# A change to a kernel

A Trainium2 kernel in raw Bass. Each change is traced through the code before it is run; then its result is given, and at the end why.

## The inputs

From the reference program:

~~~python
D_MODEL = 1024
BATCH = 1
SEQ = 512
DEPTH = 2
CTX_LEN = 256
GRID_W = 64
HEAD_DIM = 64
N_GROUPS = 4
GROUP_HEADS = D_MODEL // (N_GROUPS * HEAD_DIM)
GW = GROUP_HEADS * HEAD_DIM
D_MIX = N_GROUPS * GW
DIFF_HALF = HEAD_DIM // 2
Q_BLOCK = 128
ROPE_BASE = 10000.0
DECAY_LORA = 64
ICLR_LORA = 64
GATE_LORA = 128
RWKV_GN_EPS = 64e-5
RWKV_COLS = 3 * GW + 2 * DECAY_LORA + 2 * ICLR_LORA + GATE_LORA
GDN_CONV = 3
GDN_CHUNK = 64
GDN_COLS = 4 * GW + 4 * GROUP_HEADS
WIN_H = 8
WIN_W = 16
ATTN_COLS = 3 * GW
IN_COLS = ATTN_COLS + RWKV_COLS + GDN_COLS + ATTN_COLS
PEER_HEADS = 8
PEER_KEYS = 128
PEER_EXPERTS = PEER_KEYS * PEER_KEYS
PEER_QDIM = 256
PEER_HALF = PEER_QDIM // 2
PEER_TOPK = 16
PEER_BLOCK = 128
DN_ALPHA = (2 * DEPTH) ** 0.25
DN_BETA = (8 * DEPTH) ** -0.25
LN_EPS = 1e-5
kernel_name = 'hybrid_diffusion_parallel_groups_peer'
F32 = jnp.float32
~~~

The reference program's inputs, by name, type and shape:

~~~text
x: float32 [1, 512, 1024]
c: float32 [1, 1024]
ctx: float32 [1, 256, 1024]
c_ctx: float32 [1024]
w_ada: float32 [2, 1024, 6144]
b_ada: float32 [2, 6144]
w_in: float32 [2, 1024, 3728]
w_out: float32 [2, 1024, 1024]
ln_mix_g: float32 [2, 1024]
ln_mix_b: float32 [2, 1024]
ln_ffn_g: float32 [2, 1024]
ln_ffn_b: float32 [2, 1024]
diff_lam: float32 [2, 4, 32]
diff_norm_g: float32 [2, 64]
rwkv_mu: float32 [2, 2, 1152]
rwkv_w0: float32 [2, 2, 256]
rwkv_w2: float32 [2, 2, 64, 256]
rwkv_a0: float32 [2, 2, 256]
rwkv_a2: float32 [2, 2, 64, 256]
rwkv_g2: float32 [2, 128, 256]
rwkv_kk: float32 [2, 256]
rwkv_ka: float32 [2, 256]
rwkv_rk: float32 [2, 4, 64]
rwkv_ln_g: float32 [2, 256]
rwkv_ln_b: float32 [2, 256]
gdn_conv: float32 [2, 3, 768]
gdn_a_log: float32 [2, 2, 4]
gdn_dt_bias: float32 [2, 2, 4]
gdn_norm_g: float32 [2, 64]
nat_rpb: float32 [2, 4, 15, 31]
peer_wq: float32 [2, 1024, 2048]
peer_keys: float32 [2, 8, 2, 128, 128]
peer_u: float32 [2, 16384, 1024]
peer_v: float32 [2, 16384, 1024]
~~~

## The kernel

This version passes the check below. Parts that the changes do not touch are left out, as marked.

~~~python
from contextlib import ExitStack, contextmanager
import numpy as np
import concourse.bass as bass
import concourse.mybir as mybir
F32 = mybir.dt.float32
U32 = mybir.dt.uint32
ALU = mybir.AluOpType
ACT = mybir.ActivationFunctionType
X = mybir.AxisListType.X
P = 128
D = 1024
SEQ = 512
CTX = 256
TOK = CTX + SEQ
TILES = TOK // P
CTX_TILES = CTX // P
DEPTH = 2
# ... lines 18 to 36 left out
C = 64
# ... lines 38 to 43 left out
ALPHA = (2 * DEPTH) ** 0.25
# ... lines 45 to 67 left out
    for part, pos in ((0, t // GRID_W), (1, t % GRID_W)):
# ... lines 69 to 92 left out
def stage(nc, *names, pool_dmas=False):
    with ExitStack() as es:
        sems = [es.enter_context(nc.semaphore(n)) for n in names]
# ... lines 96 to 112 left out
def sbuf(nc, l, name, shape, dt=F32):
    return nc.sbuf_tensor(f"{name}{l}", shape, dt)
# ... lines 115 to 118 left out
    def link(ins):
        count[0] += 1
        ins.then_inc(sem, 1)
        eng.wait_ge(sem, count[0])
        return ins
# ... lines 124 to 126 left out
def over_rows(row, *shape):
    return row.unsqueeze(0).to_broadcast([P] + list(row.shape))
def ln_first(v, link, x, stats, mv, var_ready):
    for k in range(2):
        link(v.bn_stats(stats[:, k, :], x[:, k * 512:(k + 1) * 512]))
    link(v.bn_aggr(mv[:, 0:2], stats[:, :, :].rearrange("p a b -> p (a b)")))
    v.tensor_scalar(mv[:, 2:3], mv[:, 1:2], LN_EPS, None, ALU.add).then_inc(var_ready, 1)
def ln_last(v, link, out, x, mv, std_ready, n):
    v.wait_ge(std_ready, n)
    link(v.reciprocal(mv[:, 4:5], mv[:, 3:4]))
    link(v.tensor_scalar(out, x, mv[:, 0:1], mv[:, 4:5], ALU.subtract, ALU.mult))
# ... lines 138 to 142 left out
def kind_of(i):
    return 1 if i < CTX_TILES else 0
# ... lines 145 to 206 left out
        sb = lambda n, sh: es.enter_context(sbuf(nc, l, n, sh))
# ... lines 208 to 214 left out
        sb = lambda n, sh: es.enter_context(sbuf(nc, l, "qk_" + n, sh))
# ... lines 216 to 287 left out
def attend_stage(nc, l, t, s, b, consts):
    tiles = list(range(CTX_TILES, TILES)) + (list(range(CTX_TILES)) if l + 1 < DEPTH else [])
    pairs = [(i, h) for i in tiles for h in range(HEADS)]
    NX, NT = len(pairs), len(tiles)
# ... lines 292 to 298 left out
        sb = lambda n, sh: es.enter_context(sbuf(nc, l, "at_" + n, sh))
# ... lines 300 to 590 left out
    first, end = col, col + wide
# ... lines 592 to 601 left out
    for tiles in ((0, 1), (2, 3), (4, 5)):
# ... lines 603 to 611 left out
def inflow_stage(nc, l, t, s, consts):
# ... lines 613 to 625 left out
    with ExitStack() as es:
        sb = lambda n, sh: es.enter_context(sbuf(nc, l, "pp_" + n, sh))
# ... lines 628 to 630 left out
        stats, mv = [sb(f"stats{u}", [P, 2, 6]) for u in range(2)], [sb(f"mv{u}", [P, 8]) for u in range(2)]
# ... lines 632 to 656 left out
        with stage(nc, *names, pool_dmas=True) as (block, *sems):
# ... lines 658 to 662 left out
            h_in, w_in, gone = (h0_in, h1_in), (w0_in, w1_in), (gone0, gone1, gone2)
# ... lines 664 to 669 left out
            def _(sp):
                wv = t["w_in"][l].rearrange("(k p) n -> p k n", p=P)
                def load_h(i):
                    if i >= 2:
                        sp.wait_ge(ring_done, norm_job[(i - 2, 1)] + 1)
                    sp.dma_start(h[i % 2][:], s["h"][i]).then_inc(h_in[i % 2], 16)
# ... lines 676 to 705 left out
                loads = [(mu[:, 0], over_rows(t["rwkv_mu"][l, 0])), (mu[:, 2], over_rows(t["rwkv_mu"][l, 1])), (g2[:], t["rwkv_g2"][l]),
# ... lines 707 to 817 left out
            def _(act):
# ... lines 819 to 857 left out
                def sigmoids(i):
# ... lines 859 to 869 left out
                    act.activation(n8[:, 2, :], n8[:, 1, :], ACT.Sqrt).then_inc(groot_ready, 1)
# ... lines 871 to 906 left out
            def _(v):
                link = chained(v, dve_step)
                def norm(i):
                    hh, m = h[i % 2], mv[i % 2]
                    v.wait_ge(h_in[i % 2], 16 * (i // 2 + 1))
# ... lines 912 to 914 left out
                def prepare(i):
# ... lines 916 to 985 left out
                    for d in range(2):
# ... lines 987 to 989 left out
                        last = v.tensor_tensor(quantity(out, d, 3), heads_of(e_in[:, d]), heads_of(r), ALU.mult)
# ... lines 991 to 1001 left out
                    for d in range(2):
                        hs = slice(d * HEADS, (d + 1) * HEADS)
                        for n, (src, by) in enumerate(((gk, bg), (gk, beta), (gk, None), (gq, None), (gq, egc), (gk, egap), (gval, beta))):
                            if by is None:
                                last = v.tensor_copy(quantity(gout, d, n), heads_of(src))
                            else:
                                last = v.tensor_tensor(quantity(gout, d, n), heads_of(src), heads_bc(by[:, hs]), ALU.mult)
# ... lines 1009 to 1030 left out
def load_scans(eng, s, i, dst, landed):
    for k in range(2):
        for d in range(2):
            src = s["scan"][k, d].rearrange("c t g -> (c t) g")[i * P + (0 if d == 0 else 8 * C):i * P + (0 if d == 0 else 8 * C) + P, :]
            eng.dma_start(dst[:, k, d], src).then_inc(landed, 16)
# ... lines 1036 to 1040 left out
def scan_stats(v, link, x, sq, q, part, var_ready):
# ... lines 1042 to 1051 left out
    else:
        link(v.tensor_scalar(q[:, 2, 0:HEADS], q[:, 1, 0:HEADS], 1.0 / HD, GN_EPS, ALU.mult, ALU.add))
        v.tensor_scalar(q[:, 2, HEADS:], q[:, 1, HEADS:], 1.0 / HD, NORM_EPS, ALU.mult, ALU.add).then_inc(var_ready, 1)
def scan_scaled(v, link, x, q, part, lg, lb, gg, rp, gp, y, y_ready):
# ... lines 1056 to 1065 left out
    else:
        link(v.tensor_tensor(y[:, GW:2 * GW], yb, rp[:, 1], ALU.mult))
        v.tensor_tensor(y[:, 2 * GW:3 * GW], yc, gp[:], ALU.mult).then_inc(y_ready, 1)
def chunk_stage(nc, l, t, s, wq, lent, consts):
    first = mix_tiles(l)[0]
# ... lines 1071 to 1074 left out
    with ExitStack() as es:
        sb = lambda n, sh: es.enter_context(sbuf(nc, l, "ch_" + n, sh))
# ... lines 1077 to 1110 left out
        with stage(nc, *names, *[f"nat_in{u}" for u in range(SLOTS_IN)]) as (block, *sems):
            (masks_in, zeroed, diag_ready, dg_done, raw_ready, du_ready, dd_ready, ddm_ready, t_done, t_copied, at_done, at0_ready, at1_ready,
             g_done, g_kept, m_ready, begun0, begun1, flip0_done, flip1_done, xt0_ready, xt1_ready, xy0_done, xy1_done, xy0_ready, xy1_ready,
             z0_done, z1_done, rhs_done, rhs0_ready, rhs1_ready, n_done, nn0_ready, nn1_ready, ds_done, st0_ready, st1_ready,
             o_done, o_ready, dec_ready, dve_step, stored0, stored1, wq_in, y0_in, po_var, po_root, y0_ready, *nat_in) = sems
            begun, flip_done, xt_ready, xy_done, xy_ready, z_done = (begun0, begun1), (flip0_done, flip1_done), (xt0_ready, xt1_ready), (xy0_done, xy1_done), (xy0_ready, xy1_ready), (z0_done, z1_done)
            rhs_ready, nn_ready, st_ready, stored = (rhs0_ready, rhs1_ready), (nn0_ready, nn1_ready), (st0_ready, st1_ready), (stored0, stored1)
# ... lines 1118 to 1121 left out
            def store_output(eng, c, k, b):
                n, back = kept.index(c), 11 - c if c < CTX_CHUNKS else 23 - c
                for d, place in ((0, c), (1, back)):
                    eng.dma_start(s["scan"][k, d, place].rearrange("t (a b e) -> b t a e", a=2, b=2)[b],
                                  half(oo[n % 2], b)[:, k, 2 * d:2 * d + 2]).then_inc(stored[n % 2], 16)
            def chunk_used(eng, c):
                eng.wait_ge(ds_done, 2 * c + 2)
                if c in kept:
                    eng.wait_ge(o_done, kept.index(c) + 1)
            @block.sync
            def _(sp):
# ... lines 1133 to 1145 left out
                def store(c):
                    if c not in kept:
                        return
                    sp.wait_ge(o_ready, kept.index(c) + 1)
# ... lines 1150 to 1159 left out
                def load_first():
# ... lines 1161 to 1167 left out
                    for u in range(2):
                        sp.wait_ge(stored[u], 16 * 8 * len([c for n, c in enumerate(kept) if c <= last and n % 2 == u]))
                    load_scans(sp, s, first, first_row["ys"], y0_in)
                    load_factors(sp, s, first, first_row["rp"], first_row["gp"], first_row["y"], y0_in)
                    for dst, src in (("lg", "rwkv_ln_g"), ("lb", "rwkv_ln_b"), ("gg", "gdn_norm_g")):
                        sp.dma_start(first_row[dst], over_rows(t[src][l])).then_inc(y0_in, 16)
# ... lines 1174 to 1182 left out
                sp.wait_ge(y0_in, 16 * 11)
                for u in range(2):
                    sp.wait_ge(stored[u], 16 * 8 * (len(kept) // 2))
# ... lines 1186 to 1199 left out
            def _(pe):
# ... lines 1201 to 1230 left out
                def differences(c):
                    pe.wait_ge(diag_ready, c + 1)
# ... lines 1233 to 1353 left out
            def _(act):
                def keep_turned(c, g):
# ... lines 1356 to 1358 left out
                    act.activation(tp[g][c % 3][:], ps[:, A_BANKS[(0, 2, 0, 2, 1)[g]], 0:len(PAIRS[g])], ACT.Copy).then_inc(t_copied, 1)
                def keep_xy(c, lev):
                    for k in range(2):
                        act.wait_ge(xy_done[k], STEPS * c + lev)
                        act.activation(my[k][:], ps[:, B_BANK[k], 0], ACT.Copy).then_inc(xy_ready[k], 1)
# ... lines 1364 to 1372 left out
                def keep_right(c):
                    act.wait_ge(rhs_done, 2 * c + 1)
                    act.activation(rhs[0][:], ps[:, S_BANK[0], 0], ACT.Copy).then_inc(rhs_ready[0], 1)
                def keep_solution(c):
                    act.wait_ge(n_done, 2 * c + 1)
                    act.activation(nn[0][:], ps[:, S_BANK[0], 0], ACT.Copy, scale=-1.0).then_inc(nn_ready[0], 1)
                def keep_outputs(c):
                    if c in kept:
                        n = kept.index(c)
                        if n >= 2:
                            act.wait_ge(stored[n % 2], 16 * 8 * (n // 2))
                        act.wait_ge(o_done, n + 1)
                        act.activation(oo[n % 2][:], ps[:, O_BANK], ACT.Copy).then_inc(o_ready, 1)
                for d in range(2):
                    load_natural(act, 0, 1, d)
                for it in range(CHUNKS + 2):
# ... lines 1389 to 1415 left out
                    if it == CHUNKS:
                        act.wait_ge(po_var, 1)
                        act.activation(first_row["rr"][:, 3, :], first_row["rr"][:, 2, :], ACT.Sqrt).then_inc(po_root, 1)
# ... lines 1419 to 1422 left out
            def _(v):
# ... lines 1424 to 1426 left out
                def diagonal(c):
# ... lines 1428 to 1430 left out
                    v.tensor_tensor(diag[:], eye_s, gc(c), ALU.mult).then_inc(diag_ready, 1)
# ... lines 1432 to 1499 left out
                def first_stats(part):
                    if part == 0:
                        v.wait_ge(y0_in, 16 * 11)
                    scan_stats(v, link, first_row["ys"], first_row["sq"], first_row["rr"], part, po_var)
                def first_scaled(part):
                    if part == 0:
                        v.wait_ge(po_root, 1)
# ... lines 1507 to 1551 left out
                        begin(a)
                    if B:
                        join(b, 5)
                first_scaled(2)
def post_norm_first(v, link, z, y, gate, stats, mv, var_ready):
# ... lines 1557 to 1568 stand in the diff
        z = [sb(f"z{u}", [P, D]) for u in range(2)]
        y, ys, rp, gp, rr = [[first_row[n], sb(f"{n}1", sh)] for n, sh in
                             (("y", [P, D]), ("ys", [P, 2, 2, GW]), ("rp", [P, 2, GW]), ("gp", [P, GW]), ("rr", [P, 6, 2 * HEADS]))]
        lg, lb, gg, sq = [first_row[n] for n in ("lg", "lb", "gg", "sq")]
        yT = [sb("yT", [P, KT, P])[:], b["tb"][1][:].rearrange("p (k n) -> p k n", k=KT)]
        stats, mv = sb("stats", [P, 2, 6]), sb("mv", [P, 8])
# ... lines 1575 to 1588 stand in the diff
                    if j >= 2:
                        if j > 2:
                            sp.wait_ge(y_ready, j - 2)
                        sp.wait_ge(turn_done, 2 * (j - 1))
                    load_scans(sp, s, tiles[j], ys[j % 2], y_in[j % 2])
# ... lines 1594 to 1611 stand in the diff
                load_y(1)
                for k in range(1, 4):
                    load_w(k)
                load_h(0)
                for dst, src in ((g[:], over_rows(t["ln_mix_g"][l])), (bb[:], over_rows(t["ln_mix_b"][l]))):
                    sp.dma_start(dst, src).then_inc(keys_in, 16)
                sp.dma_start(b["mod"][:], over_rows(s["mods"][l][kind_of(tiles[0]), 3 * D:5 * D]).rearrange("p (a n) -> p a n", a=2)).then_inc(r["q"]["mod_in"], 16)
                for dst, src in ((b["keys"][:], t["keys"][l]), (b["iota"][:], t["k_iota"])):
                    sp.dma_start(dst, src).then_inc(keys_in, 16)
                load_h(1)
                load_y(2)
# ... lines 1623 to 1629 stand in the diff
                store(NT - 1)
                sp.wait_ge(stored, 16 * NT)
            @block.tensor
            def _(pe):
                def turn_y(j):
                    if j:
                        pe.wait_ge(y_ready, j)
                        pe.wait_ge(yT_ready, 2 * j)
                    if j == 2:
                        pe.wait_ge(r["q"]["q_ready"], 2)
                        pe.wait_ge(r["q"]["s_ready"], 2)
                    for h in range(2):
                        for k in range(4):
                            kk = 4 * h + k
                            tr = pe.transpose(ps[:, 4 + h, k * P:(k + 1) * P], y[j % 2][:, kk * P:(kk + 1) * P], consts["ident"][:])
# ... lines 1645 to 1652 stand in the diff
                        for h in range(2):
                            mm = pe.matmul(ps[:, mix_bank(j) + h, :], yT[j % 2][:, k, :], w[:, k, h * 512:(h + 1) * 512], start=(k == 0), stop=(k == KT - 1))
                    mm.then_inc(mix_done, 1)
                turn_y(0)
                mix(0)
# ... lines 1658 to 1660 left out
                pe.wait_ge(keys_in, 64)
# ... lines 1662 to 1671 left out
            def _(act):
                def po_roots(j):
                    act.wait_ge(po_var, j)
                    act.activation(rr[j % 2][:, 3, :], rr[j % 2][:, 2, :], ACT.Sqrt).then_inc(po_root, 1)
                def z_root(j):
                    act.wait_ge(z_var, j + 1)
                    act.activation(mv[:, 3:4], mv[:, 2:3], ACT.Sqrt).then_inc(z_std, 1)
                def turned_y(j):
                    if j >= 2:
                        act.wait_ge(mix_done, j - 1)
# ... lines 1682 to 1687 stand in the diff
                turned_y(1)
                z_root(0)
                route_root(act, r, 0)
                for n in range(2):
                    route_turned(act, r, 0, n)
# ... lines 1693 to 1696 left out
                for q in range(2):
                    route_keep_scores(act, r, 0, q)
                po_roots(3)
                turned_y(2)
# ... lines 1701 to 1716 stand in the diff
                def po_first(j):
                    u = j % 2
                    v.wait_ge(y_in[u], 128 * ((j + 1) // 2))
                    for part in range(4):
                        scan_stats(v, link, ys[u], sq, rr[u], part, po_var)
                def po_last(j):
                    u = j % 2
                    v.wait_ge(po_root, j)
                    for part in range(3):
# ... lines 1726 to 1734 stand in the diff
                    ln_first(v, link, x, stats, mv, z_var)
                def post_last(j):
                    x = z[j % 2]
                    ln_last(v, link, x[:], x[:], mv, z_std, j + 1)
                    if j == 0:
                        v.wait_ge(keys_in, 64)
                    link(v.tensor_tensor(x[:], x[:], g[:], ALU.mult))
                    v.tensor_tensor(x[:], x[:], bb[:], ALU.add).then_inc(z_ready, 1)
                def route_steps(first, last):
                    for n in range(first, last):
                        route_half_step(v, link, r, 0, n, r["q"]["half_slot"])
# ... lines 1746 to 1749 left out
                v.wait_ge(z_ready, 1)
# ... lines 1751 to 1758 left out
                route_steps(0, 8)
                if NT > 4:
                    po_first(4)
                    route_steps(8, 10)
                    po_last(4)
                    route_steps(10, 12)
# ... lines 1765 to 1786 stand in the diff
def top16(v, link, src, spare, vals, inds):
    link(v.max(vals[:, 0:8], src))
    link(v.max_index(inds[:, 0:8], vals[:, 0:8], src))
    link(v.match_replace(out=spare, in_to_replace=vals[:, 0:8], in_values=src, imm_value=-3e38))
# ... lines 1791 to 1798 left out
    sb = lambda n, sh, dt=F32: es.enter_context(sbuf(nc, l, "ro_" + n, sh, dt))
# ... lines 1800 to 1809 left out
def route_turn(pe, r, p):
    b, q, ps, n = r["b"], r["q"], r["ps"], p - r["first"]
    pe.wait_ge(q["tb_ready"], n + 1)
# ... lines 1813 to 1842 left out
def route_root(act, r, p):
    b, q, n = r["b"], r["q"], p - r["first"]
    act.wait_ge(q["var_ready"], n + 1)
    act.activation(b["mv"][:, 3:4], b["mv"][:, 2:3], ACT.Sqrt).then_inc(q["std_ready"], 1)
def route_turned(act, r, p, h):
    b, q, n = r["b"], r["q"], p - r["first"]
    act.wait_ge(q["tr_done"], 2 * n + h + 1)
    act.activation(b["tbT"][:, 4 * h:4 * h + 4, :].rearrange("p k n -> p (k n)"), r["ps"][:, r["tr_banks"][h]], ACT.Copy).then_inc(q["tbT_ready"], 1)
def route_keep_queries(act, r, p, g):
# ... lines 1852 to 1855 left out
    act.activation(b["qT"][:, g % 2].rearrange("p k n -> p (k n)"), r["ps"][:, banks[g % len(banks)]], ACT.Copy).then_inc(q["q_ready"], 1)
def route_keep_scores(act, r, p, g):
# ... lines 1858 to 1861 left out
    act.activation(b["sc"][:, 4 * g:4 * g + 4, :].rearrange("p k n -> p (k n)"), r["ps"][:, banks[g % len(banks)]], ACT.Copy).then_inc(q["s_ready"], 1)
def route_exps(act, r, p, heads=slice(0, PH), ready="gap_ready", done="exp_ready", n=None):
    b, q = r["b"], r["q"]
    act.wait_ge(q[ready], p - r["first"] + 1 if n is None else n)
# ... lines 1866 to 1878 stand in the diff
    link(v.tensor_tensor(x[:], x[:], b["mod"][:, 0, :], ALU.add))
    v.sem_inc(q["tb_ready"], 1)
    v.sem_inc(q["mod_free"], 1)
def route_search(v, link, r, hp):
# ... lines 1883 to 1898 left out
    for x, (op, by) in enumerate(((ALU.logical_shift_right, 4), (ALU.bitwise_and, 15))):
# ... lines 1900 to 1921 left out
    link(v.tensor_scalar(i0[:, hs], i0[:, hs], r["consts"]["layer"][:, 2:3], None, ALU.add))
# ... lines 1923 to 1945 left out
HALF_STEPS = 21
def route_half_step(v, link, r, part, n, slot_ready):
    q, hs = r["q"], HALF_HEADS[part]
    if n < 8:
        v.wait_ge(q[("s_ready", "half_s_kept")[part]], n // 4 + 1)
# ... lines 1951 to 1957 left out
    elif n < 20:
        route_extract(v, link, r, hs, n - 14)
    else:
        route_finish(v, link, r, 0, hs, slot_ready, q["half_exp"], 1)
HALF_QUERY_AT = [1 + j for j in range(8)]
HALF_SCORE_AT = [6, 10]
# ... lines 1964 to 1970 stand in the diff
EXPS_AT = 72 + 5 * 9 // 2 + 1
def peer_stage(nc, l, t, s, b, wq, lent, consts, out):
    tiles = mix_tiles(l)
    NT = len(tiles)
    N = NT * SLOTS
    kind = lambda p: tiles[p] < CTX_TILES
    changes = lambda p: p > 0 and kind(p) != kind(p - 1)
    loads = lambda p: sum(changes(x) for x in range(1, p + 1))
    with ExitStack() as es:
        sb = lambda n, sh, dt=F32: es.enter_context(sbuf(nc, l, "pe_" + n, sh, dt))
        g, bb = lent[:, 1, 0:D], lent[:, 1, D:2 * D]
# ... lines 1982 to 1998 stand in the diff
            def row_here(eng, n):
                eng.wait_ge(row_in[n % RING], 16 * (n // RING + 1))
            @block.gpsimd
            def _(pool):
                for n in range(N):
# ... lines 2004 to 2007 left out
                    if n >= RING:
                        old = n - RING
                        pool.wait_ge(pe_used, old + 1)
                    k = n % SLOTS
                    gather_row(pool, t["peer_uv"], ring[:, n % RING, :], slot[n // SLOTS % 3][:, k:k + 1]).then_inc(row_in[n % RING], 16)
                pool.wait_ge(pe_used, N)
            @block.sync
            def _(sp):
                def route_loads(p):
                    if p >= 2:
# ... lines 2018 to 2023 stand in the diff
                        sp.dma_start(mod[:], over_rows(s["mods"][l][kind_of(tiles[p]), 3 * D:5 * D]).rearrange("p (a n) -> p a n", a=2)).then_inc(mod_in, 16)
# ... lines 2025 to 2030 stand in the diff
                def store(p):
# ... lines 2032 to 2050 stand in the diff
                    p, k = n // SLOTS, n % SLOTS
                    if k == 0 and p >= 2:
                        pe.wait_ge(z_ready, p - 1)
                    pe.wait_ge(diag_ready, n + 1)
                    row_here(pe, n)
# ... lines 2056 to 2058 left out
                    mm.then_inc(pe_used, 1)
# ... lines 2060 to 2070 left out
                for step in range(N):
                    p, k = step // SLOTS, step % SLOTS
                    weigh(step)
                    if p == 0 and k in HALF_QUERY_AT:
                        half_query(HALF_QUERY_AT.index(k))
                    if p == 0 and k in HALF_SCORE_AT:
                        half_scores(HALF_SCORE_AT.index(k))
                    if p + 1 < NT:
                        at = late(p, k)
# ... lines 2080 to 2086 stand in the diff
                        if at in SCORE_AT:
                            route_scores(pe, r, p + 1, SCORE_AT.index(at))
            @block.scalar
            def _(act):
                def root(m, ready, done, n):
                    act.wait_ge(ready, n)
                    act.activation(m[:, 3:4], m[:, 2:3], ACT.Sqrt).then_inc(done, 1)
                def weight(n):
                    p, k = n // SLOTS, n % SLOTS
                    col = slice(k, k + 1)
                    act.wait_ge(dots_done, n + 1)
                    act.activation(wts[p % 2][:, col], raw[p % 2][:, col], ACT.Gelu).then_inc(gelu_done, 1)
                    act.wait_ge(gelu_done, n + 1)
                    act.activation(wts[p % 2][:, col], wts[p % 2][:, col], ACT.Copy, scale=gates[p % 2][:, col]).then_inc(w_ready, 1)
                    act.wait_ge(w_ready, n + 1)
                    if n >= DIAGS:
                        act.wait_ge(pe_used, n - DIAGS + 1)
                    act.activation(diag[:, n % DIAGS, :], consts["ident"][:], ACT.Copy, scale=wts[p % 2][:, col]).then_inc(diag_ready, 1)
                def half_keep_queries(g):
                    act.wait_ge(half_q_done, g + 1)
                    act.activation(b["qT"][:, g].rearrange("p k n -> p (k n)"), ps[:, g], ACT.Copy).then_inc(half_q_kept, 1)
                def half_keep_scores(g):
                    act.wait_ge(half_s_done, g + 1)
                    act.activation(b["sc"][:, 8 + 4 * g:12 + 4 * g, :].rearrange("p k n -> p (k n)"), ps[:, 2 + g], ACT.Copy).then_inc(half_s_kept, 1)
                for step in range(N):
                    p, k = step // SLOTS, step % SLOTS
                    weight(step)
                    if p and k == 6:
                        root(ymv, y_var, y_std, p)
                    if p == 0 and k - 1 in HALF_QUERY_AT[3::4]:
                        half_keep_queries(HALF_QUERY_AT[3::4].index(k - 1))
                    if p == 0 and k - 1 in HALF_SCORE_AT:
                        half_keep_scores(HALF_SCORE_AT.index(k - 1))
                    if p == 0 and k == HALF_EXPS_AT:
# ... lines 2121 to 2130 stand in the diff
                            if p == 0 and at - 1 == SCORE_AT[0]:
                                act.wait_ge(half_slot, 1)
                            route_keep_scores(act, r, p + 1, SCORE_AT.index(at - 1))
                        if at == EXPS_AT:
                            route_exps(act, r, p + 1)
                root(ymv, y_var, y_std, NT)
            @block.vector
            def _(v):
                link = chained(v, dve_step)
                def dot(n):
# ... lines 2141 to 2143 left out
                    v.scalar_tensor_tensor(row, row, 1.0, tb[p % 2][:], ALU.mult, ALU.mult, accum_out=raw[p % 2][:, k:k + 1]).then_inc(dots_done, 1)
                def post(p, part):
                    if part == 0:
                        v.wait_ge(pe_used, SLOTS * (p + 1))
                        v.wait_ge(gate_in, 16 * (1 + loads(p)))
                        link(v.tensor_tensor(y[:], y_of(p), gate[:], ALU.mult))
                    elif part == 1:
                        v.wait_ge(res_in, 16 * (p + 1))
                        link(v.scalar_tensor_tensor(z[:], z[:], ALPHA, y[:], ALU.mult, ALU.add))
                    elif part == 2:
                        ln_first(v, link, z, ystats, ymv, y_var)
                    elif part == 3:
                        ln_last(v, link, z[:], z[:], ymv, y_std, p + 1)
                    elif part == 4:
                        if p == 0:
                            v.wait_ge(const_in, 32)
# ... lines 2160 to 2165 stand in the diff
                    if p and 3 <= k < 6:
                        post(p - 1, k - 3)
# ... lines 2168 to 2176 stand in the diff
                    if p == 0 and k in HALF_AT:
                        route_half_step(v, link, r, 1, HALF_AT[k], half_slot)
                for part in range(6):
                    post(NT - 1, part)
def build(nc, t, out):
    with ExitStack() as es:
        dram = lambda n, s: nc.dram_tensor(n, s, F32, kind="Internal").ap()
        s = {
            "cond": dram("cond_dram", (P, KT, 32)),
            "h": dram("h_dram", (TILES + 1, P, D)),
# ... lines 2187 to 2192 stand in the diff
            "gd": dram("gd_dram", (2 * TILES, 2, 2, 2, C, 7, 2, HD)),
            "gdcol": dram("gdcol_dram", (2 * TILES * 2, 2, 2, C, HEADS)),
            "gdpost": dram("gdpost_dram", (TILES, P, GW)),
            "scan": dram("scan_dram", (2, 2, 24, C, GW)),
        }
        consts = {}
        for name, key in (("ident", "k_ident"), ("sums", "k_sums"), ("rows", "k_rows")):
            ap = t[key]
            consts[name] = es.enter_context(nc.sbuf_tensor("c_" + name, list(ap.shape), F32))
# ... lines 2202 to 2252 left out
~~~

## The check

Each version is built for the chip and then run in the instruction-level simulator with its race detector on. The run must end, and the outputs must be finite and agree with the reference within bounds. A version can fail by a data race, a semaphore race, a deadlock, NaN or inf, wrong values, a read of memory that it has not written, or a refusal by the build. The simulator fills memory that was never written with NaN and refuses most reads of bytes that still belong to an earlier tile.

## Change 1, to the kernel above

~~~diff
--- before.py
+++ after.py
@@ -1557,12 +1557,11 @@
     link(v.tensor_tensor(y, y, gate, ALU.mult))
     link(v.scalar_tensor_tensor(z[:], z[:], ALPHA, y, ALU.mult, ALU.add))
     ln_first(v, link, z, stats, mv, var_ready)
+FIRST_LATE = 2
 def outflow_stage(nc, l, t, s, b, w, wq, lent, consts):
     tiles = mix_tiles(l)
     first_row = first_rows(lent)
     NT = len(tiles)
-    changes = lambda j: j > 0 and (tiles[j] < CTX_TILES) != (tiles[j - 1] < CTX_TILES)
-    loads = lambda j: 1 + sum(changes(x) for x in range(1, j + 1))
     with ExitStack() as es:
         sb = lambda n, sh: es.enter_context(sbuf(nc, l, "mx_" + n, sh))
         g, bb, gate = sb("g", [P, D]), sb("b", [P, D]), lent[:, 1, 2 * D:3 * D]
@@ -1575,14 +1574,14 @@
         ps = es.enter_context(psum(nc, l, "mx_ps", [P, 8, 512]))
         mix_bank = lambda j: (6, 0)[j % 2]
         mixed = lambda j: ps[:, mix_bank(j):mix_bank(j) + 2].rearrange("p a b -> p (a b)")
-        names = ["w0_in", "w1_in", "w2_in", "w3_in", "keys_in", "y0_in", "y1_in", "h0_in", "h1_in", "gate_in", "po_var", "po_root", "y_ready", "turn_done", "yT_ready", "mix_done", "mix_free", "z_var", "z_std",
+        names = ["w0_in", "w1_in", "w2_in", "w3_in", "keys_in", "y0_in", "y1_in", "h0_in", "h1_in", "gate_in", "po_var", "po_root", "y_ready", "turn_done", "yT_ready", "mix_done", "mix_free", "mix_kept", "z_var", "z_std",
                  "z_ready", "stored"]
         with stage(nc, *names, *ROUTE_SEMS) as (block, *sems):
-            (w0_in, w1_in, w2_in, w3_in, keys_in, y0_in, y1_in, h0_in, h1_in, gate_in, po_var, po_root, y_ready, turn_done, yT_ready, mix_done, mix_free, z_var, z_std,
+            (w0_in, w1_in, w2_in, w3_in, keys_in, y0_in, y1_in, h0_in, h1_in, gate_in, po_var, po_root, y_ready, turn_done, yT_ready, mix_done, mix_free, mix_kept, z_var, z_std,
              z_ready, stored, *rs) = sems
             y_in, h_in, w_in = (y0_in, y1_in), (h0_in, h1_in), (w0_in, w1_in, w2_in, w3_in)
             r = {"b": b, "q": dict(zip(ROUTE_SEMS, rs)), "ps": ps, "q_banks": (2, 4), "s_banks": (3, 5), "tr_banks": (4, 5), "wq": wq,
-                 "consts": consts, "first": 0, "tb_from": z[0], "mod_loads": lambda p: 1}
+                 "consts": consts, "first": 0, "tb_from": lambda p: z[0], "mod_loads": lambda p: 1}
             @block.sync
             def _(sp):
                 def load_y(j):
@@ -1594,18 +1593,16 @@
                     if j > 1:
                         load_factors(sp, s, tiles[j], rp[j % 2][:], gp[j % 2][:], y[j % 2], y_in[j % 2])
                 def load_h(j):
-                    if j >= 2:
-                        sp.wait_ge(stored, 16 * (j - 1))
-                    if j == 2:
-                        sp.wait_ge(r["q"]["tb_ready"], 1)
-                    sp.dma_start(z[j % 2][:], s["h"][tiles[j]]).then_inc(h_in[j % 2], 16)
-                    if j == 0 or changes(j):
-                        if j:
-                            sp.wait_ge(z_ready, j)
+                    sp.dma_start(z[j][:], s["h"][tiles[j]]).then_inc(h_in[j], 16)
+                    if j == 0:
                         sp.dma_start(gate[:], over_rows(s["mods"][l][kind_of(tiles[j]), 2 * D:3 * D])).then_inc(gate_in, 16)
                 def store(j):
-                    sp.wait_ge(z_ready, j + 1)
-                    sp.dma_start(s["h"][tiles[j]], z[j % 2][:]).then_inc(stored, 16)
+                    if j < FIRST_LATE:
+                        sp.wait_ge(z_ready, j + 1)
+                        sp.dma_start(s["h"][tiles[j]], z[j][:]).then_inc(stored, 16)
+                    else:
+                        sp.wait_ge(mix_kept, j - FIRST_LATE + 1)
+                        sp.dma_start(s["mix"][tiles[j]], z[j % 2][:]).then_inc(stored, 16)
                 def load_w(k):
                     sp.dma_start(w[:, 2 * k:2 * k + 2], t["w_out"][l].rearrange("(k p) n -> p k n", p=P)[:, 2 * k:2 * k + 2]).then_inc(w_in[k], 16)
                 load_w(0)
@@ -1623,7 +1620,6 @@
                 load_y(3)
                 for j in range(2, NT):
                     store(j - 2)
-                    load_h(j)
                     if j + 2 < NT:
                         load_y(j + 2)
                 store(NT - 2)
@@ -1645,8 +1641,10 @@
                         tr.then_inc(turn_done, 1)
                 def mix(j):
                     pe.wait_ge(yT_ready, 2 * j + 2)
-                    if j >= 2:
+                    if 2 <= j < 2 + FIRST_LATE:
                         pe.wait_ge(mix_free, j - 1)
+                    elif j >= 2:
+                        pe.wait_ge(mix_kept, j - 1 - FIRST_LATE)
                     for k in range(KT):
                         if j == 0 and k % 2 == 0:
                             pe.wait_ge(w_in[k // 2], 16)
@@ -1682,6 +1680,12 @@
                     for h in range(2):
                         act.wait_ge(turn_done, 2 * j + h + 1)
                         act.activation(yT[j % 2][:, 4 * h:4 * h + 4, :].rearrange("p k n -> p (k n)"), ps[:, 4 + h], ACT.Copy).then_inc(yT_ready, 1)
+                def keep_mix(j):
+                    act.wait_ge(mix_done, j + 1)
+                    act.wait_ge(stored, 16 * (j - 1))
+                    if j == 2:
+                        act.wait_ge(r["q"]["tb_ready"], 1)
+                    act.activation(z[j % 2][:], mixed(j), ACT.Copy).then_inc(mix_kept, 1)
                 load_factors(act, s, tiles[1], rp[1][:], gp[1][:], y[1], y_in[1])
                 turned_y(0)
                 po_roots(1)
@@ -1701,16 +1705,18 @@
                 turned_y(3)
                 if NT > 4:
                     po_roots(4)
+                    keep_mix(2)
                     turned_y(4)
                     po_roots(5)
+                    keep_mix(3)
+                    turned_y(5)
                     route_exps(act, r, 0, HALF_HEADS[0], "half_gap", "half_exp", 1)
-                    z_root(2)
-                    turned_y(5)
+                    keep_mix(4)
+                    keep_mix(5)
                 else:
+                    keep_mix(2)
                     route_exps(act, r, 0, HALF_HEADS[0], "half_gap", "half_exp", 1)
-                    z_root(2)
-                for j in range(3, NT):
-                    z_root(j)
+                    keep_mix(3)
             @block.vector
             def _(v):
                 link = chained(v, r["q"]["dve_step"])
@@ -1726,9 +1732,9 @@
                         scan_scaled(v, link, ys[u], rr[u], part, lg, lb, gg, rp[u], gp[u], y[u], y_ready)
                 def post_first(j):
                     v.wait_ge(mix_done, j + 1)
-                    v.wait_ge(gate_in, 16 * loads(j))
-                    v.wait_ge(h_in[j % 2], 16 * (j // 2 + 1))
-                    x = z[j % 2]
+                    v.wait_ge(gate_in, 16)
+                    v.wait_ge(h_in[j], 16)
+                    x = z[j]
                     link(v.tensor_tensor(mixed(j), mixed(j), gate[:], ALU.mult))
                     v.scalar_tensor_tensor(x[:], x[:], ALPHA, mixed(j), ALU.mult, ALU.add).then_inc(mix_free, 1)
                     v.wait_ge(mix_free, j + 1)
@@ -1765,22 +1771,10 @@
                     po_first(5)
                     route_steps(12, 14)
                     po_last(5)
-                    post_first(2)
-                    route_steps(14, 15)
-                    post_last(2)
-                    route_steps(15, 20)
+                    route_steps(14, HALF_STEPS)
                 else:
-                    route_steps(8, 14)
-                    post_first(2)
-                    route_steps(14, 15)
-                    post_last(2)
-                    route_steps(15, 20)
-                for j in range(3, NT):
-                    post_first(j)
-                    if j == 3:
-                        route_steps(20, 21)
-                    post_last(j)
-RING = 8
+                    route_steps(8, HALF_STEPS)
+RING = 6
 DIAGS = 8
 def gather_row(pool, table, dst, index):
     return pool.indirect_dma_start(dst, None, table, bass.IndirectOffsetOnAxis(ap=index, axis=0))
@@ -1866,13 +1860,14 @@
     act.activation(b["ex"][:, heads], b["best"][:, heads], ACT.Exp).then_inc(q[done], 1)
 def route_norm_first(v, link, r, p):
     b, q, n = r["b"], r["q"], p - r["first"]
-    if r["tb_from"] is None:
+    src = r["tb_from"](p)
+    if src is None:
         v.wait_ge(q["tb_in"], 16 * (n + 1))
-    ln_first(v, link, r["tb_from"] or b["tb"][p % 2], b["stats"], b["mv"], q["var_ready"])
+    ln_first(v, link, src or b["tb"][p % 2], b["stats"], b["mv"], q["var_ready"])
 def route_norm_last(v, link, r, p):
     b, q, n = r["b"], r["q"], p - r["first"]
     x = b["tb"][p % 2]
-    ln_last(v, link, x[:], (r["tb_from"] or x)[:], b["mv"], q["std_ready"], n + 1)
+    ln_last(v, link, x[:], (r["tb_from"](p) or x)[:], b["mv"], q["std_ready"], n + 1)
     if r["mod_loads"](p):
         v.wait_ge(q["mod_in"], 16 * r["mod_loads"](p))
     link(v.tensor_tensor(x[:], x[:], b["mod"][:, 1, :], ALU.mult))
@@ -1964,7 +1959,10 @@
 HALF_AT = {8 + 8 * n // 5: n for n in range(HALF_STEPS)}
 HALF_EXPS_AT = 8 + 8 * 13 // 5 + 1
 LATE = 10
-QUERY_AT = [19 + 8 * j // 3 for j in range(16)]
+MIX_AT = (10, 11, 12, 14, 15, 16)
+MIX_ROOT_AT = 13
+NORM_AT = lambda p: (11, 12, 13, 16) if p + 1 < FIRST_LATE else (17, 18, 19, 22)
+QUERY_AT = [25 + 7 * j // 3 for j in range(16)]
 SCORE_AT = [QUERY_AT[4 * g + 3] + 3 for g in range(4)]
 SEARCH_AT = {SCORE_AT[n // 4] + 2 + 2 * (n % 4): n for n in range(16)}
 SEARCH_AT.update({72 + 5 * n // 2: 16 + n for n in range(ROUTE_STEPS - 16)})
@@ -1982,17 +1980,21 @@
         z, y, gate = [lent[:, 0, n * D:(n + 1) * D] for n in range(3)]
         ring, diag = sb("ring", [P, RING, 2 * D]), lent[:, 1, 2 * D:3 * D].rearrange("p (n m) -> p n m", n=DIAGS)
         tb, mod, slot, gates = b["tb"], b["mod"], b["slot"], b["gates"]
+        late_z, late_gate, late_g, late_b = [sb(n, [P, D]) for n in ("late_z", "late_gate", "late_g", "late_b")]
+        late_mv = sb("late_mv", [P, 8])
         raw, wts = [[sb(f"{n}{u}", [P, SLOTS]) for u in range(2)] for n in ("raw", "wts")]
         ystats, ymv = sb("ystats", [P, 2, 6]), sb("ymv", [P, 8])
         ps = es.enter_context(psum(nc, l, "pe_ps", [P, 8, 512]))
         y_bank = lambda p: 4 + 2 * (p % 2)
         y_of = lambda p: ps[:, y_bank(p):y_bank(p) + 2].rearrange("p a b -> p (a b)")
-        names = ["const_in", "dots_done", "pe_used", "gelu_done", "w_ready", "diag_ready", "res_in", "gate_in", "y_var", "y_std", "z_ready", "stored"]
+        names = ["const_in", "dots_done", "pe_used", "gelu_done", "w_ready", "diag_ready", "res_in", "gate_in", "y_var", "y_std", "z_ready", "stored",
+                 "mix_in", "late_in", "late_var", "late_std", "late_ready", "late_stored"]
         with stage(nc, *names, *[f"row_in{k}" for k in range(RING)], *ROUTE_SEMS, pool_dmas=True) as (block, *sems):
             const_in, dots_done, pe_used, gelu_done, w_ready, diag_ready, res_in, gate_in, y_var, y_std, z_ready, stored = sems[:12]
-            row_in, rs = sems[12:12 + RING], sems[12 + RING:]
+            mix_in, late_in, late_var, late_std, late_ready, late_stored = sems[12:18]
+            row_in, rs = sems[18:18 + RING], sems[18 + RING:]
             r = {"b": b, "q": dict(zip(ROUTE_SEMS, rs)), "ps": ps, "q_banks": (0, 1), "s_banks": (2, 3), "tr_banks": (0, 1), "wq": wq,
-                 "consts": consts, "first": 1, "tb_from": None, "mod_loads": loads}
+                 "consts": consts, "first": 1, "tb_from": lambda p: late_z if p >= FIRST_LATE else None, "mod_loads": loads}
             tb_in, mod_in, mod_free, tb_ready, slot_ready, half_slot, dve_step = [r["q"][n] for n in ("tb_in", "mod_in", "mod_free", "tb_ready", "slot_ready", "half_slot", "dve_step")]
             half_q_done, half_q_kept, half_s_done, half_s_kept = [r["q"][n] for n in ("half_q_done", "half_q_kept", "half_s_done", "half_s_kept")]
             late = lambda p, k: k - LATE if p == 0 else k
@@ -2018,6 +2020,10 @@
                         sp.wait_ge(tb_ready, p - 1)
                         sp.wait_ge(dots_done, SLOTS * (p - 1))
                     sp.dma_start(tb[p % 2][:], s["h"][tiles[p]]).then_inc(tb_in, 16)
+                    if p >= FIRST_LATE:
+                        if p > FIRST_LATE:
+                            sp.wait_ge(late_stored, 16 * (p - FIRST_LATE))
+                        sp.dma_start(late_z[:], s["mix"][tiles[p]]).then_inc(mix_in, 16)
                     if changes(p):
                         if p >= 2:
                             sp.wait_ge(mod_free, p - 1)
@@ -2025,6 +2031,8 @@
                 def post_loads(p):
                     if p:
                         sp.wait_ge(stored, 16 * p)
+                    if p >= FIRST_LATE:
+                        sp.wait_ge(late_stored, 16 * (p - FIRST_LATE + 1))
                     sp.dma_start(z[:], s["h"][tiles[p]]).then_inc(res_in, 16)
                     if p == 0 or changes(p):
                         sp.dma_start(gate[:], over_rows(s["mods"][l][kind_of(tiles[p]), 5 * D:6 * D])).then_inc(gate_in, 16)
@@ -2032,19 +2040,27 @@
                     sp.wait_ge(z_ready, p + 1)
                     first = (tiles[p] - CTX_TILES) * P
                     sp.dma_start(s["h"][tiles[p]] if l + 1 < DEPTH else out[first:first + P, :], z[:]).then_inc(stored, 16)
+                def store_late(p):
+                    sp.wait_ge(late_ready, p - FIRST_LATE + 1)
+                    sp.dma_start(s["h"][tiles[p]], late_z[:]).then_inc(late_stored, 16)
                 sp.wait_ge(dots_done, 4)
                 route_loads(1)
                 for dst, src in ((g[:], over_rows(t["ln_ffn_g"][l])), (bb[:], over_rows(t["ln_ffn_b"][l]))):
                     sp.dma_start(dst, src).then_inc(const_in, 16)
                 post_loads(0)
+                for dst, src in ((late_gate, s["mods"][l][kind_of(tiles[FIRST_LATE]), 2 * D:3 * D]), (late_g, t["ln_mix_g"][l]), (late_b, t["ln_mix_b"][l])):
+                    sp.dma_start(dst[:], over_rows(src)).then_inc(late_in, 16)
                 for p in range(NT):
                     if p and p + 1 < NT:
                         route_loads(p + 1)
                     if p:
                         store(p - 1)
                         post_loads(p)
+                        if p + 1 < NT:
+                            store_late(p + 1)
                 store(NT - 1)
                 sp.wait_ge(stored, 16 * NT)
+                sp.wait_ge(late_stored, 16 * (NT - FIRST_LATE))
             @block.tensor
             def _(pe):
                 def weigh(n):
@@ -2080,7 +2096,7 @@
                         if p == 0 and k == 16:
                             pe.wait_ge(half_q_kept, 2)
                             pe.wait_ge(half_s_kept, 2)
-                        if k == 16:
+                        if k == NORM_AT(p)[3]:
                             route_turn(pe, r, p + 1)
                         if at in QUERY_AT:
                             route_query(pe, r, p + 1, QUERY_AT.index(at))
@@ -2121,10 +2137,13 @@
                         route_exps(act, r, 0, HALF_HEADS[1], "half_gap", "half_exp", 1)
                     if p + 1 < NT:
                         at = late(p, k)
-                        if k == 12:
+                        if p + 1 >= FIRST_LATE and k == MIX_ROOT_AT:
+                            act.wait_ge(late_var, p + 2 - FIRST_LATE)
+                            act.activation(late_mv[:, 3:4], late_mv[:, 2:3], ACT.Sqrt).then_inc(late_std, 1)
+                        if k == NORM_AT(p)[1]:
                             route_root(act, r, p + 1)
-                        if k in (17, 18):
-                            route_turned(act, r, p + 1, k - 17)
+                        if k - NORM_AT(p)[3] in (1, 2):
+                            route_turned(act, r, p + 1, k - NORM_AT(p)[3] - 1)
                         if at - 1 in QUERY_AT[3::4]:
                             route_keep_queries(act, r, p + 1, QUERY_AT[3::4].index(at - 1))
                         if at - 1 in SCORE_AT:
@@ -2160,6 +2179,24 @@
                         link(v.tensor_tensor(z[:], z[:], g[:], ALU.mult))
                     else:
                         v.tensor_tensor(z[:], z[:], bb[:], ALU.add).then_inc(z_ready, 1)
+                def mix_post(p, part):
+                    n = p - FIRST_LATE
+                    if part == 0:
+                        v.wait_ge(mix_in, 16 * (n + 1))
+                        v.wait_ge(late_in, 48)
+                        link(v.tensor_tensor(late_z[:], late_z[:], late_gate[:], ALU.mult))
+                    elif part == 1:
+                        v.wait_ge(tb_in, 16 * p)
+                        link(v.scalar_tensor_tensor(late_z[:], tb[p % 2][:], ALPHA, late_z[:], ALU.mult, ALU.add))
+                    elif part == 2:
+                        ln_first(v, link, late_z, ystats, late_mv, late_var)
+                    elif part == 3:
+                        ln_last(v, link, late_z[:], late_z[:], late_mv, late_std, n + 1)
+                    elif part == 4:
+                        link(v.tensor_tensor(late_z[:], late_z[:], late_g[:], ALU.mult))
+                    else:
+                        v.tensor_tensor(late_z[:], late_z[:], late_b[:], ALU.add).then_inc(late_ready, 1)
+                        v.wait_ge(late_ready, n + 1)
                 for step in range(N):
                     p, k = step // SLOTS, step % SLOTS
                     dot(step)
@@ -2168,9 +2205,11 @@
                     if p and 7 <= k < 10:
                         post(p - 1, k - 4)
                     if p + 1 < NT:
-                        if k == 11:
+                        if p + 1 >= FIRST_LATE and k in MIX_AT:
+                            mix_post(p + 1, MIX_AT.index(k))
+                        if k == NORM_AT(p)[0]:
                             route_norm_first(v, link, r, p + 1)
-                        if k == 13:
+                        if k == NORM_AT(p)[2]:
                             route_norm_last(v, link, r, p + 1)
                         if late(p, k) in SEARCH_AT:
                             route_step(v, link, r, p + 1, SEARCH_AT[late(p, k)])
@@ -2187,6 +2226,7 @@
             "mods": [dram(f"mods{l}_dram", (2, 6 * D)) for l in range(DEPTH)],
             "p": dram("p_dram", (TOK + 4, IN_COLS)),
             "y": dram("y_dram", (TOK, D)),
+            "mix": dram("mix_dram", (TILES, P, D)),
             "rw": dram("rw_dram", (2 * TILES, 2, 2, 2, C, 5, 2, HD)),
             "rwdec": dram("rwdec_dram", (2 * TILES * 2, 2, GW)),
             "rwpost": dram("rwpost_dram", (TILES, P, 2, GW)),
~~~

### Trace

1. Hunks in order, no judgement.
   - `FIRST_LATE = 2` is added; `changes` and `loads` leave `outflow_stage`.
   - Semaphore `mix_kept` is added there, and `tb_from` becomes a callable.
   - `load_h` loses its waits. `store` stores z to `s["h"]` for j<2 and to `s["mix"]` otherwise. The loop loses `load_h(j)`.
   - PE `mix(j)` waits on `mix_kept` from j=4.
   - ACT gains `keep_mix` and loses `z_root(2..)`. `post_first` is used only for j<2, and the DVE tail is shortened.
   - `RING` goes 8→6; MIX_AT, MIX_ROOT_AT, NORM_AT and QUERY_AT are added or moved.
   - The peer stage gains late_z, late_gate, late_g, late_b, late_mv and six semaphores, the loads and stores for them, `mix_post`, and DRAM `mix`.

2. Space. Does the peer stage grow? Four [128,1024] fp32 tiles add 4×4096 = 16384 B per partition. The ring loses 2 slots × 8192 = 16384 B. `late_mv` adds 32 B plus any padding. Growth is small and the full total cannot be formed, so nothing stands against it. The unpacking `sems[:12]`, `[12:18]`, `[18:18 + RING]` matches 12+6 names followed by the rows.

3. Mix banks. mix(2) waits `mix_free` 1 and mix(3) waits 2. mix(4) waits `mix_kept` 4-1-2 = 1, meaning keep_mix(2) has read banks 6 and 7. mix(5) waits 2, meaning keep_mix(3). Each bank pair is evacuated before reuse, and keep_mix(j) itself waits `mix_done` j+1. The ACT copy is PSUM to SBUF fp32, which is legal.

4. Deadlock in outflow with NT=6? ACT runs po_roots(4), then keep_mix(2), which needs `mix_done` 3, `stored` 16 and `tb_ready` 1. mix(2) depends on turned_y(2) and `mix_free` 1, both earlier. store(0) needs `z_ready` 1, also earlier. po_roots(5) follows, and DVE `po_last(5)` waits for it, but keep_mix(2) needs nothing from there. route_exps now follows turned_y(5), which needs y_ready 5 from `po_last(5)`; that precedes step 14 on DVE. The PE order between turn_y and mix is left out, but no cycle appears in the printed lines.

5. The `stored` semaphore in outflow. `act.wait_ge(stored, 16 * (j - 1))` guards `act.activation(z[j % 2][:], ...)`. For j=2 the threshold is 16, meant to say store(0) has finished reading z[0]. Which DMAs can be in flight at that point?
   - SP runs store(0) (after z_ready 1), load_y(4) (waits y_ready and turn_done), then store(1) (after z_ready 2). None of these waits on `stored`.
   - Previously `load_h(2)` did `sp.wait_ge(stored, 16 * (j - 1))` between store(0) and store(1), and that wait was removed.
   - z_ready 2 comes from DVE `post_last(1)`, which needs z_std 2, h_in[1] and mix_done 2. No printed line makes it depend on completion of store(0) or on keep_mix(2). With NT=4, load_y(4) is absent too, and store(1) directly follows store(0).

   So with NT=4 store(0) and store(1) can both be adding to `stored` while ACT waits for 16.

6. Can that sum really mislead? The Trainium skill's DMA page says each DMA's semaphore rises as up to 16 engines finish independently, that completion is not FIFO per issuing engine, and that two DMAs in flight sharing one semaphore can satisfy a wait before the earlier has landed. With NT=4, for j=2, 16 can be some of store(0)'s increments plus some of store(1)'s.

   For j=3 the threshold is 32. store(2) is issued as soon as `mix_kept` reaches 1, with no wait for store(1). With NT=4, increments of store(1) and store(2) can mix, and keep_mix(3) would overwrite z[1] while store(1) still reads it. With NT=6, keep_mix(4) at 48 has store(2) and store(3) in the same position: store(3) needs only `mix_kept` 2, which keep_mix(3) gives before keep_mix(4) waits. keep_mix(5) at 64 likewise has store(3) and store(4).

   Does another edge save z[0]? `tb_ready` 1 orders only the DVE norm's read, and `mix_done` only PE. With NT=4 nothing else orders the DMA read before the ACT write. There, and at keep_mix(4) and keep_mix(5), the wait is ambiguous, and a data race lies behind it.

7. Gate and kinds in outflow. The gate is loaded once for tiles[0]; `late_gate` uses tiles[2]. This needs tiles 0 and 1 of the list to share a kind and the rest to share one. `mix_tiles` is left out, so it is not judged; context tiles first in layer 0 would satisfy it.

8. Peer `late_z`. route_loads(2) loads it into unused memory. route_loads(3) waits tb_ready 2 (norm_last of tile 2 has read late_z), dots_done 2·SLOTS, and `late_stored` 16. SP issues store_late(3) only after that wait, so this count is unambiguous. `mix_in` 16 and 32 are separated likewise. post_loads(2) waits late_stored 16 and post_loads(5) waits 64, covering store_late(2..5). The residual read of `s["h"]` sees the new value.

9. `mix_post` order. At p=1, k=10 multiplies; k=11 reads tb[0] after `tb_in` 32, which is route_loads(1) and (2). k=12 gives `late_var` 1, ACT roots at k=13 with threshold p+2-2 = 1, and k=14 consumes late_std 1. k=16 ends with `v.wait_ge(late_ready, n + 1)`, so the norm at k=17 reads finished data. ystats is shared with `post` at k=5, and links keep them sequential. tb[p%2] is overwritten only at k=19.

10. Schedule. QUERY_AT runs 25..60, SCORE_AT is 35, 44, 53, 63, and SEARCH_AT reaches 71 before 72. There are no key collisions. route_turn is at k=22 with ACT turning at 23 and 24, before 25. For p=0 the turn stays at 16. This leaves the order intact.

11. SP in peer for a cycle: p=1 runs route_loads(2), store(0), post_loads(1), store_late(2). mix_post(2) at p=1, k=10 needs only route_loads(2) and late_in, issued before, so it can proceed.

12. Weighing. The one fault found is `stored` in outflow: ACT waits at 16, 32, 48, 64 while the next store may already be counting. It exists in the ordering for both layers and does not depend on values. Since the detector judges ordering, it should be met in layer 0's first outflow, at keep_mix(2). The ambiguous wait would be named first, with the z overwrite against the store's read as its alternative report. The forecast is a semaphore race.

Verdict before the run: it fails with a semaphore race (chance of passing: 13 in 100).

### Result

The version failed with a semaphore race.

~~~text
SemaphoreRace: Activation (I-14181) waits for semaphore $155 stored >= 48, which can be met by SP (I-13843) (incremented it to 48) and also by SP (I-13845) (incremented it to 64): on hardware the wait may pass after either.
~~~

## Trying a fix

Steps 5 and 6 found this. The wait for 48 is `keep_mix(4)`; the increments to 48 and 64 are `store(2)` and `store(3)`. Each store must start only after its predecessor has landed. One wait in `store` also separates the other counts.

~~~diff
--- before.py
+++ after.py
@@ -1598,4 +1598,6 @@
                         sp.dma_start(gate[:], over_rows(s["mods"][l][kind_of(tiles[j]), 2 * D:3 * D])).then_inc(gate_in, 16)
                 def store(j):
+                    if j:
+                        sp.wait_ge(stored, 16 * j)
                     if j < FIRST_LATE:
                         sp.wait_ge(z_ready, j + 1)
~~~

`store(j)` now follows full completion of `store(j - 1)`, so every uncounted increment comes after those that `keep_mix` counts, and the read of `z` has ended before its overwrite. SP waits only for a store it has already issued, so no cycle arises, and no space is added. The order of kinds from the left-out `mix_tiles`, the single `late_gate` and the peer stage's new schedule remain risks that the first failure may have hidden. Chance of passing: 77 in 100.

The patched version passed the check.

The run confirms the cure in the simulator; the patched version was not run on a chip. The cause's "Each store must start only after its predecessor has landed" is too strong: a completion count per `z` slot would also separate the waits. The patch gives up overlap between successive stores, and more than the fault needs at the last one: `store(NT - 1)` follows `mix_kept` from `keep_mix(NT - 1)`, hence ACT's last `stored` wait.

## Why change 1 failed

An increment that a wait did not count is safe if it is ordered after the wait or after the increments counted. In the earlier kernel `load_h(j)` gave that order, with SP's own `stored` wait between `store(j - 2)` and `store(j - 1)`. The change removed that wait. `store(3)` then waits for `mix_kept` 2 from `keep_mix(3)`, which orders it neither after the wait in `keep_mix(4)` nor after the completion of `store(2)`. A chip would be exposed too: the Trainium skill's DMA page says two DMAs in flight on one semaphore can fill a count before the earlier has landed.

The trace in hindsight. The forecast of a semaphore race was right, and by the right cause. Steps 5 and 6 decided it; step 6 names the reported pair.

Step 12 is false in "at keep_mix(2)": the message reports the wait in `keep_mix(4)`. That the waits at 16 and 32 were not reported first likely comes from `po_roots(4)` and `po_roots(5)`, which stand before them on ACT and need load_y(4) and load_y(5), issued by SP behind store(0) and store(1). Step 6 is also too strong in "store(2) is issued as soon as `mix_kept` reaches 1": with six tiles SP first passes `load_y(5)`, which waits for `y_ready` 3 and `turn_done` 8. Neither of those is a wait for `store(1)`.

Step 4 rested in part on left-out PE lines and step 7 on the left-out `mix_tiles`. The patched version keeps the schedule and peer-stage edits and passes, so in the simulator neither those edits, covered in steps 8 to 11, nor the tile kinds that step 7 left unjudged cause a failure.

To carry over. When a change moves a wait on a DMA's completion count from the issuing queue to another engine, check that each DMA whose increment the wait does not count is ordered after that wait or after the increments it counts. If one is ordered after neither, supply one of these orders. The issuing queue can wait for the earlier DMA before it starts the next. A semaphore for each buffer slot also serves where the slot's next DMA is ordered after the wait, as it is here through `mix_kept`.
